# A change to a kernel

A Trainium2 kernel in raw Bass. Each change is traced through the code before it is run; then its result is given, and at the end why.

## The inputs

From the reference program:

~~~python
D_MODEL = 1024
BATCH = 1
SEQ = 512
DEPTH = 1
D_MIX = D_MODEL
D_MLSTM = D_MIX // 2
D_POOL = D_MIX - D_MLSTM
N_MLSTM_HEADS = 4
HEAD_DIM = D_MLSTM // N_MLSTM_HEADS
POOL_WINDOWS = (2, 4, 8, 16)
N_POOL_GROUPS = len(POOL_WINDOWS)
POOL_GROUP_DIM = D_POOL // N_POOL_GROUPS
N_DIRS = 2
N_GATE_COLS = N_DIRS * 2 * N_MLSTM_HEADS
D_IN_PROJ = 4 * D_MLSTM + N_GATE_COLS + D_POOL
D_FF = 4 * D_MODEL
CHUNK = 128
EPS = 1e-6
SSD_EXPAND = 2
D_INNER = SSD_EXPAND * D_MODEL
SSD_HEAD_DIM = 64
SSD_HEADS = D_INNER // SSD_HEAD_DIM
SSD_GROUPS = 4
SSD_HEADS_PER_GROUP = SSD_HEADS // SSD_GROUPS
SSD_STATE = 128
SSD_CONV = 4
SSD_CHUNK = 128
SSD_CONV_DIM = D_INNER + 2 * SSD_GROUPS * SSD_STATE
MLA_HEADS = 16
MLA_Q_LORA = 256
MLA_KV_LORA = 128
MLA_NOPE = 64
MLA_ROPE = 32
MLA_QK_DIM = MLA_NOPE + MLA_ROPE
MLA_V_DIM = 64
MLA_WIDTH = MLA_HEADS * MLA_V_DIM
ROPE_THETA = 10000.0
ATTN_Q_BLOCK = 128
D_FF_2 = 2816
FFN_CONV = 3
NORM_EPS = 1e-6
OFF_Z = D_INNER
def setup_inputs(seed=0):
    out = dict(first_inputs(seed))
    for name, value in second_inputs(seed + 1).items():
        if name != "x":
            out[name + "_2"] = value
    return out
def setup_inputs(seed=0):
    import zlib
    import numpy as np
    out = dict(_drawn_inputs(seed))
    spreads = {}
    factors = {'b_igate': 8.0,
     'g_head': 4.433,
     'norm_mix_g_2': 3.298,
     'conv_ssd_b_2': 4.123,
     'ssd_norm_g_2': 19.63,
     'q_a_norm_g_2': 8.0,
     'kv_a_norm_g_2': 8.0,
     'q_norm_g_2': 8.0,
     'k_norm_g_2': 8.0,
     'gate_b_2': 8.0,
     'norm_ffn_g_2': 11.54,
     'conv_ffn_b_2': 12.9,
     'd_skip_2': 42.096}
    for name, (base, spread) in spreads.items():
        noise = np.random.default_rng([zlib.crc32(name.encode()), seed]).standard_normal(out[name].shape)
        drawn = base * np.exp(spread * noise) if base else spread * noise
        out[name] = __import__('jax').numpy.asarray(drawn.astype(out[name].dtype))
    for name, factor in factors.items():
        out[name] = (out[name] * factor).astype(out[name].dtype)
    return out
~~~

## The kernel

This version passes the check below. Parts that the changes do not touch are left out, as marked.

~~~python
import numpy as np
import concourse.bass as bass
import concourse.mybir as mybir
P = 128
S = 512
D = 1024
KT = D // P
TOK = S // P
EPS = 1e-6
H1, DH = 4, 128
G1 = 36
WINDOWS = (2, 4, 8, 16)
# ... lines 13 to 37 left out
SLAB0, SLABS, FREED, PLACE, _freed, _freed_wide = {}, {}, {}, [], 0, 2
# ... lines 39 to 42 left out
        FREED[_name], _freed_wide = _freed_wide, _freed_wide + _n
    elif _name not in OWN_BANKS:
        FREED[_name], _freed = _freed, _freed + 2 * _n
# ... lines 46 to 48 left out
COLS, N_COLS = {}, 0
# ... lines 50 to 53 left out
    COLS[_name] = N_COLS
    N_COLS += _n
SH1, SC1, GT1, SH2, SC2, GT2 = (8 * n for n in range(6))
def build(nc, x_d, slabs_d, ada_d, cols_d, gate_w_d, pool_w_d, consts_d, inv_d, rope_d, qkg_d, out_d):
# ... lines 58 to 60 left out
    K = 1024
    def at(name, shape, dt, offset):
        return nc.alloc_sbuf_tensor_at(name, [P] + shape, dt, offset=base + offset)
# ... lines 64 to 68 left out
    h_hi, h_lo = h[:, 0:KT, :], h[:, KT:, :]
    A = 96 * K
    Z = A + 106 * K
    cols = at("cols", [N_COLS], f32, Z)
# ... lines 73 to 75 left out
    mask16_made = at("mask16_made", [2, P], bf16, A + 103 * K)
    ident16, causal16 = mask16[:, 0, :], mask16[:, 1, :]
# ... lines 78 to 84 stand in the diff
    kr_col = at("kr_col", [TOK, ROPE], f32, Z + 5312)
    sq = at("sq", [2, S], f32, A + 93 * K)
    rs = at("rs", [S], f32, A + 97 * K)
    t0 = at("t0", [S], f32, A + 99 * K)
    t1 = at("t1", [S], f32, A + 101 * K)
    UW = S + 2 * PAD
# ... lines 91 to 99 stand in the diff
    v1 = at("v1", [TOK, H1, DH + 1], f32, V1)
    u = at("u", [4, UW], f32, U)
    og = at("og", [4, S], f32, OG)
# ... lines 103 to 108 left out
    gw = at("gw", [KT, P], f32, A + 77 * K)
    gw_hi = at("gw_hi", [KT, P], f32r, A + 81 * K)
    gw_lo = at("gw_lo", [KT, P], f32r, A + 85 * K)
# ... lines 112 to 168 left out
    q_scale = at("q_scale", [2 * TOK, HU], f32, 15 * K + 512)
    stat = at("stat", [2, 3, HU], f32, 15 * K + 768)
# ... lines 171 to 176 stand in the diff
    pt = [at(f"pt_{n}", [1280], f32, (85, 90)[n] * K) for n in range(2)]
    mx = at("mx", [2, 3, TOK], f32, 95 * K + 768)
# ... lines 179 to 187 left out
    banks = [nc.alloc_psum_tensor(f"bank{n}", [P, S], f32) for n in range(8)]
    sems = {}
    def sem(name):
        if name not in sems:
            sems[name] = nc.alloc_semaphore(name)
        return sems[name]
# ... lines 194 to 202 left out
        def tell(self, ins, name, value):
            ins.then_inc(sem(name), 1)
            self.eng.wait_ge(sem(name), value)
# ... lines 206 to 222 left out
        first, wide = (P, a[:, 2 * P:]) if back else (7 * P, a[:, 0:8 * P])
# ... lines 224 to 235 left out
    first_banks, root_bank = [banks[n] for n in (4, 5)], banks[6]
# ... lines 237 to 248 left out
    block = nc.Block()
    with block:
# ... lines 251 to 263 stand in the diff
                if n == SLAB0["out"] + 1:
                    sp.wait_ge(sem("ada_used"), 3 * KT)
                    for k in range(0, KT, 4):
                        sp.dma_start(x[:, k:k + 4, :], x_d[:, k:k + 4, :]).then_inc(sem("x_in"), 16)
                if n == SLAB0["xbc"] + 1:
                    sp.wait_ge(sem("bank_free_wide"), FREED["ff2b"] + KT)
                    sp.dma_start(spill_x, x[:]).then_inc(sem("x_spilled"), 16)
                if n >= SLOTS:
                    sp.wait_ge(sem("tile_done"), 2 * (n - SLOTS) + 2)
                if n == SLAB0["mla"] + 3:
                    sp.wait_ge(sem("p3_made"), TOK * QH)
                    sp.wait_ge(sem("x_spilled"), 16)
                    for k in range(0, KT, 4):
                        sp.dma_start(x[:, k:k + 4, :], spill_x[:, k:k + 4, :]).then_inc(sem("x_back"), 16)
# ... lines 278 to 284 left out
            for m in range(KT):
                sp.wait_ge(sem("x_final"), m + 1)
                sp.dma_start(out_d[:, m, :], x[:, m, :]).then_inc(sem("out_sent"), 16)
            sp.wait_ge(sem("out_sent"), 16 * KT)
# ... lines 289 to 295 stand in the diff
                act.wait_ge(sem("tile_done"), 2 * SLAB0[name] + t + 1)
            def free(ins, name, t):
                do.tell(ins, "bank_free", FREED[name] + t + 1)
            def weight_head(n):
                act.wait_ge(sem(f"raw_in{n % SLOTS}"), 16 * (n // SLOTS) + 16)
# ... lines 301 to 332 stand in the diff
                    act.wait_ge(sem("h_scaled"), n)
                    src = (t0, t1)[k % 2]
                    if shift is None:
                        do.tell(fn(place[:, k, :], src[:], ACT.Copy), "h_head", n)
                    else:
                        do.tell(fn(place[:, k, :], src[:], ACT.Identity, bias=mod[:, shift + k:shift + k + 1]), "h_head", n)
            def unscaled_head(stage, m, place, gain_col, added):
                act.wait_ge(sem(added[0]), added[1] + m + 1)
# ... lines 341 to 377 stand in the diff
                free(fn(v1[:, 2 * m:2 * m + 2, 2 * c:2 * c + 2, 0:DH],
                        banks[m][:].rearrange("p (t h e) -> p t h e", t=2, h=2), ACT.Copy), name, m)
# ... lines 380 to 391 left out
            weight_head(4)
            query_key("q_1", 0)
# ... lines 394 to 399 stand in the diff
                act.wait_ge(sem("bc1_done"), n + 1)
# ... lines 401 to 409 left out
            for n in range(2 * H1):
# ... lines 411 to 418 left out
                        act.wait_ge(sem("ada_used"), 21)
# ... lines 420 to 428 left out
                if n == 3:
                    act.wait_ge(sem("ada_used"), 18)
# ... lines 431 to 441 left out
            for head in range(H1):
                act.wait_ge(sem("head_gated"), head + 1)
                do.tell(fn(y_hi[:, head, :], (t0, t1)[head % 2][:], ACT.Copy, scale=half_gain[:, head:head + 1]), "y_head", head + 1)
            for n in range(SLAB0["out"] + 2, SLAB0["out"] + 6):
# ... lines 446 to 452 stand in the diff
                    tile_ready(name, t)
# ... lines 454 to 456 left out
                    if t % 2:
                        weight_head(SLAB0[name] + t // 2 + 2)
                for n in range(8):
# ... lines 460 to 466 stand in the diff
            heads(3, place=h3_hi)
            root_copy(2)
            act.wait_ge(sem("bank_free"), FREED["misc"] + 2)
# ... lines 470 to 551 left out
                tile_ready("gates", t)
                if t == 0:
                    act.wait_ge(sem("bank_free"), FREED["gates"])
# ... lines 555 to 585 left out
            def unit_out(n):
                queries, c, tok = n < 8, n // 4 % 2, n % 4
                act.wait_ge(sem("heads_turned"), n + 1)
                for half in range(2):
                    h0 = 8 * c + 4 * half
                    ins = fn((q2 if queries else k2)[0:QK, h0:h0 + 4, P * tok:P * tok + P],
                             turned_banks(n)[half][0:QK, :].rearrange("p (h t) -> p h t", h=4), ACT.Copy,
                             scale=nope_gain if queries else 1.0)
# ... lines 594 to 634 left out
            for step in range(QH + 1):
                if step < QH:
# ... lines 637 to 639 left out
                    for i, lo, hi, used in spans(1):
                        act.wait_ge(sem("max_made"), TOK * hd + i + 1)
                        do.tell(fn(p3[hd % 2][:, used:used + hi], banks[i][:, 0:hi], ACT.Exp,
                                   scale=q_scale[:, TOK * (hd // HU) + i, hd % HU:hd % HU + 1],
                                   bias=mx[:, hd % 2, 1, i:i + 1], accum_out=mx[:, hd % 2, 2, i:i + 1]),
                                "p3_made", TOK * hd + i + 1)
                if step:
                    hd = step - 1
                    place = pt[hd % 2]
# ... lines 649 to 656 left out
            for n in range(8):
                weight_head(SLAB0["mla"] + n + 2)
# ... lines 659 to 665 stand in the diff
            act.wait_ge(sem("bank_free"), FREED["upa"] + 2)
            for name, pairs, down, rest in (("upa", range(16), "downa", 8), ("upb", range(16, UP_T), "downb", 2)):
                for pair in pairs:
                    if pair:
                        weight_head(SLAB0[name] + pair - pairs[0] + 2)
                        for m in range(2):
# ... lines 672 to 675 left out
                            free(fn(facc[:, m, :], up_banks[pair][m][:], ACT.Identity, scale=col("convf_w", TAPS_F * tile + TAPS_F - 1),
                                    bias=col("convf_b", tile)), name, t)
                    act.wait_ge(sem("fconv_done"), pair + 1)
                    do.tell(fn(fgate[:], facc[:, 0, :], ACT.Silu), "fgate_made", pair + 1)
                for n in range(rest):
                    weight_head(SLAB0[down] + n + 2)
# ... lines 682 to 688 stand in the diff
                dve.wait_ge(sem("w_head"), n + 1)
                part = slice(0, width(n))
                do.tell(dve.tensor_tensor(w_lo[:, n % SLOTS, part], raw[:, n % SLOTS, part], w_hi[:, n % SLOTS, part].bitcast(f32),
                                          ALU.subtract), "w_split", n + 1)
# ... lines 693 to 706 stand in the diff
                        between()
                    s = SLAB0[name] + (m if wide else m // 2)
                    dve.wait_ge(sem("tile_done"), 2 * s + (2 if wide else m % 2 + 1))
                    bank = banks[(2 if wide else 0) + m % 2]
                    if gate is None:
                        ins = dve.tensor_tensor(x[:, m, :], bank[:], x[:, m, :], ALU.add)
                    else:
                        ins = dve.scalar_tensor_tensor(x[:, m, :], bank[:], mod[:, gate + m:gate + m + 1], x[:, m, :],
                                                       ALU.mult, ALU.add)
                    free(ins, name, m, "bank_free_wide" if wide else "bank_free")
                    if total:
# ... lines 718 to 722 left out
                        else:
                            do(dve.tensor_tensor(square, x[:, m, :], x[:, m, :], ALU.mult))
                            if weighted is not None:
                                ins = dve.scalar_tensor_tensor(t0[:], square, weighted[:, m:m + 1], t0[:], ALU.mult, ALU.add)
# ... lines 727 to 730 left out
                            ins = dve.tensor_tensor(acc, acc, square, ALU.add)
# ... lines 732 to 735 left out
                    if unscaled is not None:
                        stage, place_hi, place_lo, gain_col = unscaled
                        first = KT * (stage - 3)
                        dve.wait_ge(sem("u_head"), first + m + 1)
                        do.tell(dve.scalar_tensor_tensor(place_lo[:, m, :], x[:, m, :], gain_col(m), place_hi[:, m, :].bitcast(f32),
                                                         ALU.mult, ALU.subtract), "u_ready", first + m + 1)
                    if (wide or m % 2) and not (total and m == KT - 1):
# ... lines 743 to 756 stand in the diff
                do(dve.tensor_tensor(mod[:, part].rearrange("p (i m) -> p i m", i=4), turned,
                                     cols[:, first:first + 16].rearrange("p (i m) -> p i m", i=4), ALU.add))
            def mod_gain(first, scale, name):
# ... lines 760 to 775 stand in the diff
                            "h_scaled", first + k + 1)
                scaled(0)
                for k in range(KT):
                    if k + 1 < KT:
                        scaled(k + 1)
                    dve.wait_ge(sem("h_head"), first + k + 1)
                    src, head = (t0, t1)[k % 2][:], place[0][:, k, :].bitcast(f32)
                    if shift is None:
                        ins = dve.tensor_tensor(place[1][:, k, :], src, head, ALU.subtract)
                    else:
                        ins = dve.scalar_tensor_tensor(place[1][:, k, :], src, mod[:, shift + k:shift + k + 1], head,
                                                       ALU.add, ALU.subtract)
                    do.tell(ins, "h_ready", first + k + 1)
                    if stage == 2 and k == 3:
                        weight_tail(slab + 1)
                if stage > 2:
                    weight_tail(slab + 2)
# ... lines 793 to 814 stand in the diff
            li, lf, r2, r3 = (rows[0:G1, n, :] for n in range(4))
# ... lines 816 to 844 left out
            do(dve.memset(pick1[:].bitcast(f32), 0.0))
# ... lines 846 to 852 stand in the diff
                place = p1[:, back, :]
# ... lines 854 to 861 left out
            def normalised(n):
# ... lines 863 to 872 left out
                for t in range(TOK):
                    out, num, scale = hm[:, t, head, :], halves[t // 2][:, t % 2, 0:DH], den_col[:, back, t:t + 1]
# ... lines 875 to 908 left out
            for head in range(H1):
                scale = head_scale[:, TOK * head:TOK * head + TOK].unsqueeze(2).to_broadcast([P, TOK, DH])
# ... lines 911 to 924 left out
            for head in range(H1):
                if head + 1 < H1:
                    head_gated(head + 1)
# ... lines 928 to 934 stand in the diff
                do(dve.memset(pick[:].bitcast(f32), 0.0))
# ... lines 936 to 946 left out
            for half, (up, down) in enumerate((("ff1a", "ff2a"), ("ff1b", "ff2b"))):
                for t in range(16):
                    dve.wait_ge(sem("bank_free"), FREED[up] + t + 1)
# ... lines 950 to 964 left out
            dve.wait_ge(sem("bank_free"), FREED["misc"] + 4)
# ... lines 966 to 988 left out
            def dt_weighted(n):
                quad, tok = n // 4, n % 4
                dve.wait_ge(sem("xs_turned"), n + 1)
                scale = dt_col[:, tok, 8 * quad:8 * quad + 8].unsqueeze(2).to_broadcast([P, 8, SSD_P])
# ... lines 993 to 996 left out
                dve.wait_ge(sem("bank_free"), FREED["xbc"] + n + 1)
# ... lines 998 to 1179 left out
            for step in range(QH + 2):
                if step < QH:
                    hd = step
                    for half in range(2):
                        totals = mx[:, hd % 2, 2, 2 * half:2 * half + 2]
# ... lines 1185 to 1213 left out
            for up, pairs in (("upa", range(16)), ("upb", range(16, UP_T))):
                for pair in pairs:
                    place = pair - pairs[0]
                    if pair:
                        weight_tail(SLAB0[up] + place + 2)
                    for m in range(2):
                        dve.wait_ge(sem("bank_free"), FREED[up] + 2 * place + m + 1)
# ... lines 1221 to 1225 left out
                        for tap in range(TAPS_F - 1):
                            ins = dve.scalar_tensor_tensor(acc, pad[:, tap:tap + S], col("convf_w", TAPS_F * tile + tap),
# ... lines 1228 to 1237 left out
            for m in range(KT):
# ... lines 1239 to 1241 left out
                if m in (1, 3):
                    weight_tail(SLAB0["downb"] + m // 2 + 2)
# ... lines 1244 to 1250 stand in the diff
            pool.wait_ge(sem("inv_in"), 16)
            for g, size in enumerate(WINDOWS):
                pool.wait_ge(sem("bank_free"), FREED["u"] + g + 1)
# ... lines 1254 to 1265 left out
            pool.wait_ge(sem("h_scaled"), 3 * KT)
# ... lines 1267 to 1273 left out
            for hd in range(QH):
                for i, lo, hi, used in spans(1):
                    if i % 2 == 0:
                        pool.wait_ge(sem("totals_inverted"), 2 * hd + i // 2 + 1)
                    part, total = p3[hd % 2][:, used:used + hi], mx[:, hd % 2, 2, i:i + 1]
# ... lines 1279 to 1285 stand in the diff
                return pe.matmul(out, w[1], a[0], start=False, stop=stop)
            def weights(slab, tile, n=1):
                part = slice(P * tile, P * (tile + n))
                return w_hi[:, slab % SLOTS, part], w_lo[:, slab % SLOTS, part]
            def product(name, hi, lo, kt=KT, slabs=None, stage=None, between=None, made=None):
                wide = name in WIDE
                bank0, which = (2, "bank_free_wide") if wide else (0, "bank_free")
                for n in range(SLABS[name]) if slabs is None else slabs:
# ... lines 1294 to 1296 left out
                    pe.wait_ge(sem("w_split"), slab + 1)
                    if n == 0 and stage is not None:
                        if FREED[name]:
                            pe.wait_ge(sem("bank_free"), FREED[name])
                        for k in range(KT):
                            pe.wait_ge(sem("h_ready"), KT * (stage - 1) + k + 1)
# ... lines 1303 to 1308 left out
                    for m in range(1 if wide else 2):
                        t = n if wide else 2 * n + m
                        if FREED[name] + t > 1:
                            pe.wait_ge(sem(which), FREED[name] + t - 1)
                        for k in range(kt):
                            if t == 0 and made is not None:
                                pe.wait_ge(sem(made[0]), made[1] + k + 1)
# ... lines 1316 to 1328 stand in the diff
                last.then_inc(sem("total_used"), 1)
            def spread(column, name):
                for t in range(TOK):
                    last = pe.matmul(root_bank[:, P * t:P * t + P], column[:, t:t + 1].to_broadcast([P, P]), ident, start=True, stop=True)
                last.then_inc(sem(name), 1)
            def spread_root(n):
                pe.wait_ge(sem("root_inverted"), n)
                spread(rs_col, "root_spread")
            def product_from_unscaled(name, u, h, stage, totals):
                slab = SLAB0[name]
                pe.wait_ge(sem("w_split"), slab + 1)
                for k in range(KT):
                    pe.wait_ge(sem("u_ready"), KT * (stage - 3) + k + 1)
# ... lines 1342 to 1348 left out
                pe.wait_ge(sem("w_split"), slab + 2)
                pe.wait_ge(sem("bank_free"), FREED[name])
                for k in range(KT):
                    pe.wait_ge(sem("h_ready"), KT * (stage - 1) + k + 1)
# ... lines 1353 to 1359 left out
            def mod_sums(third, bank):
                pe.wait_ge(sem("ada_used"), KT * (third + 1))
                for part in range(4):
                    last = pe.matmul(bank[32 * part:32 * part + 32, :], ones[:], ada_sum[third - 1][:, S * part:S * part + S],
# ... lines 1364 to 1378 stand in the diff
                pe.wait_ge(sem("w_split"), slab + 1)
                pe.wait_ge(sem("bank_free"), FREED[name] + t - 1)
                for k in range(KT):
                    last = three(banks[m][:], weights(slab, KT * m + k), (h_hi[:, k, :], h_lo[:, k, :]), k == 0, k == KT - 1)
                last.then_inc(sem("tile_done"), 1)
# ... lines 1384 to 1390 stand in the diff
                        last = three(banks[m][:, 256 * half:256 * half + 256], (h_hi[:, k, tok], h_lo[:, k, tok]),
                                     weights(slab, 2 * k, 2), k == 0, k == KT - 1)
# ... lines 1393 to 1418 stand in the diff
            pe.wait_ge(sem("gate_rows"), 1)
# ... lines 1420 to 1430 left out
            def pass_scores(n):
# ... lines 1432 to 1434 left out
                for j, lo, hi, used in paired(back):
                    bank, first = [(b, used - b0) for b, b0, b1 in score_rows(back) if b0 <= used < b1][0]
# ... lines 1437 to 1454 left out
            pe.wait_ge(sem("bank_free"), FREED["v_0"] + 2)
# ... lines 1456 to 1468 left out
                        pe.wait_ge(sem("bank_free"), FREED["k_1"] + 2)
# ... lines 1470 to 1490 left out
                pe.wait_ge(sem("w_split"), slab + 1)
# ... lines 1492 to 1496 left out
                    pe.wait_ge(sem("bank_free"), FREED["out"])
# ... lines 1498 to 1510 left out
                    pe.wait_ge(sem("bank_free"), FREED["out"] + 2 * n + m - 1)
# ... lines 1512 to 1563 left out
                        pe.wait_ge(sem("bank_free"), FREED["xbc"] + XS_T + BC_T)
# ... lines 1565 to 1573 left out
                pe.wait_ge(sem("w_split"), slab + 1)
                if pair != 1:
                    pe.wait_ge(sem("bank_free"), FREED["z"] + pair - 1)
# ... lines 1577 to 1581 left out
                pe.wait_ge(sem("w_split"), slab + 1)
                pe.wait_ge(sem("bank_free"), FREED["gates"] + t - 1)
# ... lines 1584 to 1639 left out
                pe.wait_ge(sem("w_split"), slab + 1)
                pe.wait_ge(sem("qn_made"), 3 if queries else 1)
                if n == 0:
                    pe.wait_ge(sem("bank_free"), FREED["gates"] + 16)
# ... lines 1644 to 1675 left out
                pe.wait_ge(sem("w_split"), SSD_AT[t] + 1)
# ... lines 1677 to 1729 left out
                    pe.wait_ge(sem("w_split"), slab + 1)
# ... lines 1731 to 1752 left out
                pe.wait_ge(sem("w_split"), slab + 1)
                pe.wait_ge(sem("bank_free"), FREED["mla"] + t - 1)
# ... lines 1755 to 1766 left out
                pe.wait_ge(sem("w_split"), slab + 1)
                if t >= 6:
                    pe.wait_ge(sem("bank_free"), FREED["upa"] + t - 5)
# ... lines 1770 to 1775 left out
            pe.wait_ge(sem("w_split"), down + 1)
# ... lines 1777 to 1780 left out
                        pe.wait_ge(sem("bank_free"), FREED["downb"] + m - 1)
# ... lines 1782 to 1849 left out
    cols = np.concatenate([by_name[name] for name in COLS], axis=1)
    ada = one["w_ada"].reshape(KT, P, 3, 2048).transpose(2, 0, 1, 3).reshape(3 * KT, P, 2048)
    x_t = f["x"][0].T.reshape(KT, P, S).transpose(1, 0, 2)
    at = np.arange(P)
# ... lines 1854 to 1872 left out
~~~

## The check

Each version is built for the chip and then run in the instruction-level simulator with its race detector on. The run must end, and the outputs must be finite and agree with the reference within bounds. A version can fail by a data race, a semaphore race, a deadlock, NaN or inf, wrong values, a read of memory that it has not written, or a refusal by the build. The simulator fills memory that was never written with NaN and refuses most reads of bytes that still belong to an earlier tile. The race detector takes semaphore waits and drains, with what follows from them, as order. Queue order serves between TensorE's matmuls and transposes, except in the row-tile case below; on another engine it does not order a compute instruction's write after an earlier compute instruction's read, whatever the distance. It also counts as data races, when nothing orders them, two engines on one PSUM bank and 32-partition quadrant, reads included; two matmuls from different row tiles of one tiling mode into one bank and quadrant; and two Pool instructions in which different Q7 cores both read or both write the same 16 partitions, the cores being counted from each operand's start partition. A wait on an engine's compute instruction covers its earlier compute instructions. Most reads of SBUF or PSUM bytes last written under another tensor's name are refused, padding included.

## Change 1, to the kernel above

~~~diff
--- before.py
+++ after.py
@@ -78,7 +78,7 @@
     mod = at("mod", [48], f32, Z + 3968)
     gain = at("gain", [16], f32, Z + 4160)
     small = at("small", [16], f32, Z + 4224)
-    eps, c_act = small[:, 0:1], small[:, 8:16]
+    eps, c_act, one_of_32 = small[:, 0:1], small[:, 8:16], small[:, 6:7]
     mean = at("mean", [P], f32, Z + 4288)
     ones = at("ones", [32], f32, Z + 4800)
     pick = at("pick", [32], f32r, Z + 4928)
@@ -91,9 +91,12 @@
     V1, U, OG, HM, P1 = (A + 16 * K, A + 16 * K + 8256, A + 24640 + 8448, A + 33088 + 8 * K, A + 33088 + 16 * K)
     SUM1, SUM2, TAIL = P1 + 10 * K, P1 + 18 * K, P1 + 26 * K
     X0, X1, INV = 0, 8 * K, A + 77 * K
-    ADA_AT = [A + n * 8 * K for n in range(7)] + [SUM2] + [OG, HM] + [X0, X1, OG, INV] * 2 + [X0, X1, OG, X0, X1, X0]
-    ADA_USER = {8: 5, 9: 6, 12: 8, 14: 10, 15: 11, 16: 12, 17: 13, 18: 14, 19: 15, 20: 16, 21: 18, 22: 19, 23: 21}
-    ada_chunk = [at(f"ada_chunk_{n}", [2048], f32, place) for n, place in enumerate(ADA_AT)]
+    ADA_AT = [None] * KT + [OG, HM] + [X0, X1, OG, INV] * 2 + [X0, X1, OG, X0, X1, X0]
+    ADA_USER = {8: 5, 9: 7, 12: 8, 14: 10, 15: 11, 16: 12, 17: 13, 18: 14, 19: 15, 20: 16, 21: 18, 22: 19, 23: 21}
+    ada_chunk = [at(f"ada_chunk_{n}", [2048], f32, place) if n >= KT else None for n, place in enumerate(ADA_AT)]
+    ada_pair = [at(f"ada_pair_{n}", [KT, 2, 2 * P], f32, A + 16 * K * n) for n in range(4)]
+    tile_rows = at("tile_rows", [2, 2 * P], f32, A + 93 * K)
+    first_sq = at("first_sq", [KT, S], f32, 80 * K)
     ada_sum = [at(f"ada_sum_{n}", [2048], f32, place) for n, place in enumerate((SUM1, SUM2))]
     mod_row = at("mod_row", [S], f32, TAIL)
     qk = at("qk", [8, S], f32, A)
@@ -171,6 +174,7 @@
     k_sum = small[:, 4:8]
     nope_gain = gain[0:QK, 0:1]
     eps_squared = small[:, 4:5]
+    first_root = kr_col[:, 0, 0:TOK]
     rs_x_col, rs_col = small[:, 8:8 + TOK], small[:, 12:12 + TOK]
     spill_x = nc.dram_tensor("spill_x", (P, KT, S), f32, kind="Internal").ap()
     p3 = [at(f"p3_{n}", [1280], f32, place) for n, place in enumerate((80 * K, A + 48 * K))]
@@ -251,13 +255,23 @@
         @block.sync
         def _(sp):
             sp.dma_start(cols[:], cols_d).then_inc(sem("cols_in"), 16)
-            for k in range(0, KT, 4):
-                sp.dma_start(x[:, k:k + 4, :], x_d[:, k:k + 4, :]).then_inc(sem("x_in"), 16)
+            sp.dma_start(x[:, 0:4, :], x_d[:, 0:4, :]).then_inc(sem("x_head_in"), 16)
+            sp.dma_start(x[:, 4:, :], x_d[:, 4:, :]).then_inc(sem("x_in"), 16)
             sp.dma_start(consts[:], consts_d).then_inc(sem("consts_in"), 16)
-            sp.dma_start(gw[:], gate_w_d).then_inc(sem("gate_w_in"), 16)
+            by_tile = ada_d[0:KT].rearrange("n p (s c) -> p n s c", s=2)
+            def ada_tiles(first, last, name):
+                place = ada_pair[first // 2][:, :, :, P * (first % 2):P * (first % 2) + P * (last - first)]
+                for part in range(2):
+                    sp.dma_start(place[:, :, part, :], by_tile[:, :, part, P * first:P * last]).then_inc(sem(name), 16)
+            ada_tiles(0, 1, "ada_in0")
             for n in range(N_SLABS):
                 if n == 1:
-                    sp.wait_ge(sem("ada_in6"), 16)
+                    ada_tiles(1, 2, "ada_in1")
+                    sp.dma_start(gw[:], gate_w_d).then_inc(sem("gate_w_in"), 16)
+                    ada_tiles(2, 4, "ada_in2")
+                if n == 2:
+                    ada_tiles(4, 6, "ada_in3")
+                    ada_tiles(6, 8, "ada_in4")
                 if n == 3:
                     sp.wait_ge(sem("gates_done"), 1)
                     sp.dma_start(pool_w[:], pool_w_d).then_inc(sem("pool_w_in"), 16)
@@ -289,7 +303,7 @@
         @block.scalar
         def _(act):
             do = Steps(act, "act_step")
-            n_sq, n_root = 0, 0
+            n_root = 1
             def fn(out, in_, f, **kw):
                 return act.activation(out, in_, f, **kw)
             def tile_ready(name, t):
@@ -301,32 +315,15 @@
                 if n >= SLOTS:
                     act.wait_ge(sem("tile_done"), 2 * (n - SLOTS) + 2)
                 do.tell(fn(w_hi[:, n % SLOTS, 0:width(n)], raw[:, n % SLOTS, 0:width(n)], ACT.Copy), "w_head", n + 1)
-            def squares(tiles, buf):
-                nonlocal n_sq
-                for tile in tiles:
-                    if n_sq >= 2:
-                        act.wait_ge(sem("sq_used"), n_sq - 1)
-                    n_sq += 1
-                    do.tell(fn(buf[:, (n_sq - 1) % 2, :], tile, ACT.Square), "sq_ready", n_sq)
-            def root(buf, totals=None, floor=eps):
+            def root(totals, floor=eps):
                 nonlocal n_root
-                if totals is None:
-                    act.wait_ge(sem("sq_used"), n_sq)
-                else:
-                    act.wait_ge(sem("total_used"), totals)
-                if n_root:
-                    act.wait_ge(sem("root_used"), n_root)
+                act.wait_ge(sem("total_used"), totals)
+                act.wait_ge(sem("root_used"), n_root)
                 n_root += 1
-                if totals is None:
-                    do.tell(fn(buf[:], banks[7][:], ACT.Sqrt, bias=floor), "root_ready", n_root)
-                else:
-                    do.tell(fn(rs_col, banks[7][:, 0:TOK], ACT.Sqrt, bias=floor), "root_ready", n_root)
+                do.tell(fn(rs_col, banks[7][:, 0:TOK], ACT.Sqrt, bias=floor), "root_ready", n_root)
             def root_copy(n):
                 act.wait_ge(sem("root_spread"), n)
                 do.tell(fn(rs[:], root_bank[:], ACT.Copy), "root_copied", n - 1)
-            def norm():
-                squares([x[:, k, :] for k in range(KT)], sq)
-                root(rs)
             def heads(stage, shift=None, place=h_hi):
                 for k in range(KT):
                     n = KT * (stage - 1) + k + 1
@@ -341,37 +338,49 @@
                 do.tell(fn(place[:, m, :], x[:, m, :], ACT.Copy, scale=gain_col), "u_head", KT * (stage - 3) + m + 1)
             def ada_load(n):
                 act.dma_start(ada_chunk[n][:], ada_d[n, :, :]).then_inc(sem(f"ada_in{n % 12}"), 16)
-            for n in range(KT):
-                ada_load(n)
             act.wait_ge(sem("cols_in"), 16)
             act.wait_ge(sem("set"), 1)
             do.tell(fn(c_act, cols[:, COLS["c"]:COLS["c"] + KT], ACT.Silu), "c_ready", 1)
-            act.wait_ge(sem("x_in"), 32)
-            norm()
+            for k in range(KT):
+                act.wait_ge(sem("x_head_in" if k < 4 else "x_in"), 16)
+                do.tell(fn(first_sq[:, k, :], x[:, k, :], ACT.Square), "first_squared", k + 1)
+            def tile_copy(j):
+                act.wait_ge(sem("ada_rows"), j + 1)
+                do.tell(fn(tile_rows[:, j % 2, :], banks[(4, 7)[j % 2]][:, 0:2 * P], ACT.Copy), "ada_copied", j + 1)
+            def first_head(k):
+                act.wait_ge(sem("h_scaled"), k + 1)
+                do.tell(fn(h_hi[:, k, :], (t0, t1)[k % 2][:], ACT.Identity, bias=mod[:, SH1 + k:SH1 + k + 1]), "h_head", k + 1)
+            tile_copy(0)
+            act.wait_ge(sem("first_summed"), 1)
+            do.tell(fn(first_root, banks[5][:, 0:TOK], ACT.Sqrt, bias=eps), "root_ready", 1)
             weight_head(0)
+            tile_copy(1)
+            for j in range(0, KT, 2):
+                if j:
+                    tile_copy(j)
+                    tile_copy(j + 1)
+                first_head(j)
+                first_head(j + 1)
+                if j == 2:
+                    weight_head(1)
             def mod_copy(third, bank):
-                act.wait_ge(sem("mod_rows"), third) if third else act.wait_ge(sem("ada_used"), KT)
-                do.tell(fn(mod_row[:], bank[:], ACT.Copy), "mod_row", third + 1)
+                act.wait_ge(sem("mod_rows"), third)
+                do.tell(fn(mod_row[:], bank[:], ACT.Copy), "mod_row", third)
             def ada_refill(first, last):
                 for n in range(first, last):
                     if n in ADA_USER:
                         act.wait_ge(sem("ada_used"), ADA_USER[n] + 1)
                     ada_load(n)
-            mod_copy(0, banks[4])
-            ada_refill(KT, KT + 2)
-            heads(1, SH1)
-            ada_refill(KT + 2, KT + 4)
-            for n in range(1, 3):
-                weight_head(n)
+            ada_refill(KT, KT + 4)
+            weight_head(2)
             act.wait_ge(sem("gates_done"), 1)
             do(fn(rows[0:G1, 0, :], banks[5][0:G1, :], ACT.Identity, bias=col("gate_bias", 0, 0, G1)))
             do.tell(fn(rows[0:G1, 1, :], banks[5][64:64 + G1, :], ACT.Identity, bias=col("gate_bias", 0, 64, G1)),
                     "gates_biased", 1)
-            ada_refill(KT + 4, KT + 6)
             def query_key(name, t):
                 first = 4 * (name[0] == "k") + 2 * int(name[2])
                 tile_ready(name, t)
-                free(fn(qk[:, first + t, :], banks[t][:], ACT.Copy, scale=1.0 if first >= 4 else DH ** -0.5), name, t)
+                free(fn(qk[:, first + t, :], banks[2 + t if name == "k_0" else t][:], ACT.Copy, scale=1.0 if first >= 4 else DH ** -0.5), name, t)
             def value(name, m):
                 c = int(name[2])
                 tile_ready(name, m)
@@ -394,6 +403,7 @@
             act.wait_ge(sem("a_turned"), 1)
             do(fn(a_col[:], banks[6][:, 0:TOK * G1].rearrange("p (t g) -> p t g", t=TOK), ACT.Copy))
             do.tell(fn(floor_col[:], banks[7][:, 0:TOK * G1].rearrange("p (t g) -> p t g", t=TOK), ACT.Exp), "cols_made", 1)
+            ada_refill(KT + 4, KT + 6)
             def exponentials1(n):
                 head, back = n // 2, n % 2
                 r = 32 * back + head
@@ -446,7 +456,7 @@
                 weight_head(n)
                 if n == SLAB0["out"] + 3:
                     mod_copy(2, banks[5])
-            root(rs, totals=1)
+            root(1)
             heads(2, SH2)
             for half, name in enumerate(("ff1a", "ff1b")):
                 for t in range(16):
@@ -460,7 +470,7 @@
                     weight_head(SLAB0[name.replace("1", "2")] + n + 2)
                     if name == "ff1b":
                         unscaled_head(3, n, h_hi, gain[:, n:n + 1], ("bank_free_wide", FREED["ff2b"]))
-            root(rs, totals=2, floor=eps_squared)
+            root(2, floor=eps_squared)
             act.wait_ge(sem("total_used"), 3)
             do.tell(fn(rs_x_col, banks[2][:, 0:TOK], ACT.Sqrt, bias=eps), "x_root", 1)
             weight_head(SLAB0["xbc"])
@@ -659,7 +669,7 @@
                 if n >= 4:
                     for m in (2 * n - 8, 2 * n - 7):
                         unscaled_head(4, m, u4_hi, col("g_ffn2", m), ("bank_free", FREED["wo"]))
-            root(rs, totals=4)
+            root(4)
             weight_head(SLAB0["upa"] + 2)
             heads(4)
             root_copy(3)
@@ -682,7 +692,7 @@
         @block.vector
         def _(dve):
             do = Steps(dve, "dve_step")
-            n_root = 0
+            n_root = 1
             def free(ins, name, t, which="bank_free"):
                 do.tell(ins, which, FREED[name] + t + 1)
             def weight_tail(n):
@@ -693,14 +703,11 @@
             def split(hi, lo, src):
                 do(dve.tensor_copy(hi, src))
                 return dve.tensor_tensor(lo, src, hi.bitcast(f32), ALU.subtract)
-            def inverse_root(buf):
+            def inverse_root():
                 nonlocal n_root
                 n_root += 1
                 dve.wait_ge(sem("root_ready"), n_root)
-                if n_root == 1:
-                    do(dve.reciprocal(buf[:], buf[:]))
-                else:
-                    do.tell(dve.reciprocal(rs_col, rs_col), "root_inverted", n_root - 1)
+                do.tell(dve.reciprocal(rs_col, rs_col), "root_inverted", n_root - 1)
             def add_to_x(name, gate=None, wide=False, total=0, between=None, weighted=None, unscaled=None):
                 for m in range(KT):
                     if between is not None and m == 7:
@@ -743,14 +750,14 @@
                         weight_tail(s + 2)
             def add_chunk(n):
                 acc = ada_sum[n // KT - 1][:]
-                dve.wait_ge(sem(f"ada_in{n % 12}"), 16 * (n // 12) + 16)
+                dve.wait_ge(sem(f"ada_in{n % 12}"), 48 if 12 <= n < 17 else 32 if n >= 20 else 16)
                 if n % KT == 0:
                     ins = dve.tensor_scalar(acc, ada_chunk[n][:], c_act[:, 0:1], None, ALU.mult)
                 else:
                     ins = dve.scalar_tensor_tensor(acc, ada_chunk[n][:], c_act[:, n % KT:n % KT + 1], acc, ALU.mult, ALU.add)
                 do.tell(ins, "ada_used", n + 1)
             def mod_third(third):
-                dve.wait_ge(sem("mod_done"), third + 1)
+                dve.wait_ge(sem("mod_done"), third)
                 part = slice(16 * third, 16 * third + 16)
                 first = COLS["b_ada"] + 16 * third
                 turned = banks[5 if third == 2 else 4][:].rearrange("p (m i r) -> p i m r", m=4, i=4)[:, :, :, 0]
@@ -760,16 +767,14 @@
                 do(dve.scalar_tensor_tensor(gain[:, first:first + KT], mod[:, scale:scale + KT], 1.0,
                                             cols[:, COLS[name]:COLS[name] + KT], ALU.add, ALU.mult))
             def modulated(stage, scale, shift=None, place=(h_hi, h_lo), slab=None):
-                spread = rs
-                if stage > 1:
-                    inverse_root(rs)
-                    if stage == 3:
-                        dve.wait_ge(sem("x_root"), 1)
-                        do(dve.reciprocal(rs_x_col, rs_x_col))
-                    if stage > 2:
-                        weight_tail(slab + 1)
-                    dve.wait_ge(sem("root_spread"), n_root - 1)
-                    spread = root_bank
+                inverse_root()
+                if stage == 3:
+                    dve.wait_ge(sem("x_root"), 1)
+                    do(dve.reciprocal(rs_x_col, rs_x_col))
+                if stage > 2:
+                    weight_tail(slab + 1)
+                dve.wait_ge(sem("root_spread"), n_root - 1)
+                spread = root_bank
                 first = KT * (stage - 1)
                 def scaled(k):
                     do.tell(dve.scalar_tensor_tensor((t0, t1)[k % 2][:], x[:, k, :], scale(k), spread[:], ALU.mult, ALU.mult),
@@ -793,22 +798,58 @@
                 do.tell(dve.tensor_copy(small[:, 2:3], small[:, 0:1]), "root_used", n_root)
             do(dve.memset(small[:], EPS))
             do(dve.memset(eps_squared, EPS * EPS))
+            do(dve.memset(one_of_32, 1.0 / 32))
             do(dve.memset(ones[:], 1.0))
             do.tell(dve.memset(mean[:], 1.0 / D), "set", 1)
             for n in range(2):
                 do.tell(dve.memset(small[:, 3:4], 0.0), "bank_free_wide", n + 1)
-            dve.wait_ge(sem("gate_w_in"), 16)
-            do.tell(split(gw_hi[:], gw_lo[:], gw[:]), "gate_w_split", 1)
-            inverse_root(rs)
+            dve.wait_ge(sem("first_squared"), 2)
+            do(dve.tensor_tensor(rs[:], first_sq[:, 0, :], first_sq[:, 1, :], ALU.add))
+            for k in range(2, KT):
+                dve.wait_ge(sem("first_squared"), k + 1)
+                ins = dve.tensor_tensor(rs[:], rs[:], first_sq[:, k, :], ALU.add)
+                if k < KT - 1:
+                    do(ins)
+                else:
+                    do.tell(ins, "first_total", 1)
+            def modulation(j):
+                dve.wait_ge(sem("ada_used"), j + 1)
+                by_part = [a.rearrange("p (s k) -> p s k", s=2)[:, :, at_k:at_k + 1]
+                           for a, at_k in ((mod[:, 0:16], j), (banks[(4, 7)[j % 2]][:, 2 * P:2 * P + 2], 0),
+                                           (cols[:, COLS["b_ada"]:COLS["b_ada"] + 16], j))]
+                do(dve.tensor_tensor(by_part[0], by_part[1], by_part[2], ALU.add))
+                do.tell(dve.scalar_tensor_tensor(gain[:, j:j + 1], mod[:, SC1 + j:SC1 + j + 1], 1.0,
+                                                 cols[:, COLS["g_mix"] + j:COLS["g_mix"] + j + 1], ALU.add, ALU.mult),
+                        "tile_modulated", j + 1)
+            def first_scaled(k):
+                do.tell(dve.scalar_tensor_tensor((t0, t1)[k % 2][:], x[:, k, :], gain[:, k:k + 1], root_bank[:], ALU.mult, ALU.mult),
+                        "h_scaled", k + 1)
+            def first_tail(k):
+                dve.wait_ge(sem("h_head"), k + 1)
+                do.tell(dve.scalar_tensor_tensor(h_lo[:, k, :], (t0, t1)[k % 2][:], mod[:, SH1 + k:SH1 + k + 1],
+                                                 h_hi[:, k, :].bitcast(f32), ALU.add, ALU.subtract), "h_ready", k + 1)
+            modulation(0)
+            dve.wait_ge(sem("root_ready"), 1)
+            do.tell(dve.reciprocal(first_root, first_root), "first_inverted", 1)
             weight_tail(0)
-            mod_third(0)
-            mod_gain(0, SC1, "g_mix")
-            modulated(1, lambda k: gain[:, k:k + 1], SH1)
+            modulation(1)
+            dve.wait_ge(sem("first_spread"), 1)
+            for j in range(0, KT, 2):
+                if j:
+                    modulation(j)
+                    modulation(j + 1)
+                first_scaled(j)
+                first_scaled(j + 1)
+                first_tail(j)
+                first_tail(j + 1)
+                if j == 0:
+                    dve.wait_ge(sem("gate_w_in"), 16)
+                    do.tell(split(gw_hi[:], gw_lo[:], gw[:]), "gate_w_split", 1)
+                if j == 2:
+                    weight_tail(1)
+            do.tell(dve.tensor_copy(small[:, 2:3], small[:, 0:1]), "root_used", 1)
             do(dve.memset(row_parts[:].bitcast(f32), 0.0))
-            for n in range(1, 3):
-                weight_tail(n)
-            for n in range(KT, KT + 2):
-                add_chunk(n)
+            weight_tail(2)
             do.tell(dve.memset(v1[:, :, :, DH:DH + 1], 1.0), "v1_ones", 1)
             do(dve.tensor_scalar(half_gain[:], cols[:, COLS["g_head"]:COLS["g_head"] + H1], 0.5, None, ALU.mult))
             dve.wait_ge(sem("gates_biased"), 1)
@@ -846,7 +887,7 @@
             do(dve.tensor_copy(pick1[0:G1, :], ident[0:G1, 0:G1]))
             do.tell(dve.tensor_copy(pick1[64:64 + G1, :], ident[64:64 + G1, 64:64 + G1]), "gate_rows", 1)
             weight_tail(4)
-            for n in range(KT + 2, KT + 4):
+            for n in range(KT, KT + 4):
                 add_chunk(n)
             def weighted(n):
                 head, back = n // 2, n % 2
@@ -928,7 +969,7 @@
                 head_tail(head)
             weight_tail(SLAB0["out"] + 1)
             mod_third(1)
-            dve.wait_ge(sem("x_in"), 64)
+            dve.wait_ge(sem("x_in"), 48)
             def last_third():
                 mod_third(2)
                 mod_gain(8, SC2, "g_ffn")
@@ -1244,7 +1285,7 @@
         @block.gpsimd
         def _(pool):
             do = Steps(pool, "pool_step")
-            pool.wait_ge(sem("ada_used"), 5)
+            pool.wait_ge(sem("ada_used"), 6)
             do.tell(pool.memset(u[:], 0.0), "u_zeroed", 1)
             pool.wait_ge(sem("h_scaled"), KT)
             do(pool.memset(win[:], 0.0))
@@ -1279,7 +1320,6 @@
                     pool.tensor_scalar(part, part, total, 1.0, ALU.mult, ALU.mult).then_inc(sem("p3_scaled"), 1)
         @block.tensor
         def _(pe):
-            n_sq = 0
             def three(out, w, a, start, stop):
                 pe.matmul(out, w[0], a[0], start=start, stop=False)
                 pe.matmul(out, w[0], a[1], start=False, stop=False)
@@ -1316,13 +1356,6 @@
                             last = three(banks[bank0 + t % 2][:], weights(slab, (16 if wide else KT) * m + k),
                                          (hi[:, k, :], lo[:, k, :]), k == 0, k == kt - 1)
                         last.then_inc(sem("tile_done"), 2 if wide else 1)
-            def sum_squares(n, buf, bank=banks[7]):
-                nonlocal n_sq
-                for k in range(n):
-                    pe.wait_ge(sem("sq_ready"), n_sq + 1)
-                    pe.matmul(bank[:], mean[:], buf[:, n_sq % 2, :], start=k == 0, stop=k == n - 1)\
-                      .then_inc(sem("sq_used"), 1)
-                    n_sq += 1
             def column_totals(squares, bank=banks[7]):
                 for t in range(TOK):
                     last = pe.matmul(bank[:, t:t + 1], squares[:, P * t:P * t + P], mean[:, 0:1], start=True, stop=True)
@@ -1364,15 +1397,24 @@
                                      start=True, stop=True)
                 last.then_inc(sem("mod_rows"), 1)
             def mod_turn(third, bank):
-                pe.wait_ge(sem("mod_row"), third + 1)
+                pe.wait_ge(sem("mod_row"), third)
                 for m in range(4):
                     last = pe.transpose(bank[:, P * m:P * m + P], mod_row[:, P * m:P * m + P], ident)
                 last.then_inc(sem("mod_done"), 1)
-            def mod_chunk(n):
-                pe.wait_ge(sem(f"ada_in{n}"), 16)
-                for part in range(4):
-                    last = pe.matmul(banks[4][32 * part:32 * part + 32, :], c_act[:, n:n + 1].to_broadcast([P, 32]),
-                                     ada_chunk[n][:, S * part:S * part + S], start=n == 0, stop=n == KT - 1)
+            def rows_of_tile(j):
+                pe.wait_ge(sem(f"ada_in{j if j < 2 else j // 2 + 1}"), 32)
+                if j >= 2:
+                    pe.wait_ge(sem("tile_modulated"), j - 1)
+                for n in range(KT):
+                    place = banks[(4, 7)[j % 2]][32 * (n % 4):32 * (n % 4) + 32, 0:2 * P].rearrange("p (s c) -> p s c", s=2)
+                    last = pe.matmul(place, c_act[:, n:n + 1].to_broadcast([P, 32]),
+                                     ada_pair[j // 2][:, n, :, P * (j % 2):P * (j % 2) + P], start=n < 4, stop=n >= 4)
+                last.then_inc(sem("ada_rows"), 1)
+            def turn_rows(j):
+                pe.wait_ge(sem("ada_copied"), j + 1)
+                for part in range(2):
+                    last = pe.matmul(banks[(4, 7)[j % 2]][:, 2 * P + part:2 * P + part + 1], tile_rows[:, j % 2, P * part:P * part + P],
+                                     one_of_32, start=True, stop=True)
                 last.then_inc(sem("ada_used"), 1)
             def tile(name, t):
                 slab, m = SLAB0[name] + t // 2, t % 2
@@ -1384,7 +1426,7 @@
             def value_tile(name, m):
                 slab = SLAB0[name]
                 pe.wait_ge(sem("w_split"), slab + 1)
-                pe.wait_ge(sem("bank_free"), FREED[name] + m - 1)
+                pe.wait_ge(sem("bank_free"), FREED["q_0"] + m + 1 if name == "v_0" else FREED[name] + m - 1)
                 for half in range(2):
                     tok = slice(P * (2 * m + half), P * (2 * m + half + 1))
                     for k in range(KT):
@@ -1393,26 +1435,48 @@
                 last.then_inc(sem("tile_done"), 1)
             pe.wait_ge(sem("set"), 1)
             pe.wait_ge(sem("c_ready"), 1)
-            for n in range(2):
-                mod_chunk(n)
-            sum_squares(KT, sq)
-            for n in range(2, KT):
-                mod_chunk(n)
+            rows_of_tile(0)
+            turn_rows(0)
+            pe.wait_ge(sem("first_total"), 1)
+            for t in range(TOK):
+                last = pe.matmul(banks[5][:, t:t + 1], rs[:, P * t:P * t + P], mean[:, 0:1], start=True, stop=True)
+            last.then_inc(sem("first_summed"), 1)
+            rows_of_tile(1)
+            turn_rows(1)
             pe.wait_ge(sem("consts_in"), 16)
-            mod_turn(0, banks[4])
-            pe.wait_ge(sem("gate_w_split"), 1)
-            pe.wait_ge(sem("w_split"), 1)
-            for k in range(KT):
+            pe.wait_ge(sem("first_inverted"), 1)
+            spread(first_root, "first_spread")
+            def gates_step(k):
+                last = three(banks[5][:], (gw_hi[:, k, :], gw_lo[:, k, :]), (h_hi[:, k, :], h_lo[:, k, :]), k == 0, k == KT - 1)
+                if k == KT - 1:
+                    last.then_inc(sem("gates_done"), 1)
+            def first_step(slab, k):
+                if k == 0:
+                    pe.wait_ge(sem("w_split"), slab + 1)
                 pe.wait_ge(sem("h_ready"), k + 1)
-                gates = three(banks[5][:], (gw_hi[:, k, :], gw_lo[:, k, :]), (h_hi[:, k, :], h_lo[:, k, :]), k == 0, k == KT - 1)
-                if k == KT - 1:
-                    gates.then_inc(sem("gates_done"), 1)
                 for m in range(2):
-                    last = three(banks[m][:], weights(0, KT * m + k), (h_hi[:, k, :], h_lo[:, k, :]), k == 0, k == KT - 1)
+                    last = three(banks[2 * slab + m][:], weights(slab, KT * m + k), (h_hi[:, k, :], h_lo[:, k, :]), k == 0, k == KT - 1)
                     if k == KT - 1:
                         last.then_inc(sem("tile_done"), 1)
-            for t in range(2):
-                tile("k_0", t)
+            first_step(0, 0)
+            first_step(0, 1)
+            for j in (2, 4, 6):
+                rows_of_tile(j)
+                if j == 2:
+                    pe.wait_ge(sem("gate_w_split"), 1)
+                gates_step(j - 2)
+                turn_rows(j)
+                rows_of_tile(j + 1)
+                gates_step(j - 1)
+                turn_rows(j + 1)
+                for k in {2: (), 4: (0, 1, 2, 3), 6: (4, 5)}[j]:
+                    first_step(1, k)
+                first_step(0, j)
+                first_step(0, j + 1)
+            gates_step(6)
+            gates_step(7)
+            first_step(1, 6)
+            first_step(1, 7)
             for m in range(2):
                 value_tile("v_0", m)
             tile("q_1", 0)
~~~

### Trace

1. Hunks in diff order.
- `small`: new `one_of_32 = small[:, 6:7]`.
- ADA map: chunks 0..7 are dropped. `ada_pair` 0..3 lie at A+16K*n, `tile_rows` at A+93K, `first_sq` at 80K. `ADA_USER[9]` goes from 6 to 7.
- `first_root` is a view of `kr_col`.
- Sync: `x_head_in`/`x_in`, tile loads on `ada_in0..4`, gate weights moved to n == 1.
- ACT: squares, `tile_copy` (banks 4, 7), square root from bank 5, heads per tile, refills moved, k_0 read from banks 2 and 3. `root` loses its first form.
- DVE: chunk wait values, `mod_third`, sum into `rs`, `modulation`, scaled/tail pairs, `x_in` 48.
- Pool: `ada_used` 6.
- PE: `rows_of_tile`, `turn_rows`, sums in bank 5, spread in bank 6, interleaved gates (bank 5), slab 0 (banks 0, 1), slab 1 (banks 2, 3), and a new v_0 wait.

2. Loads. `by_tile` is [P, 8, 2, 1024]. For tiles 2..3 the destination part is [P, 8, 256], as is the source part. A pair holds 8*2*256*4 = 16384 bytes, so the four cover A..A+64K, below `gw` at A+77K. Each of `ada_in0..4` gets two DMAs, 32. `j if j < 2 else j // 2 + 1` gives 0,1,2,2,3,3,4,4. Each wait asks for the full 32, which the Trainium skill's page on DMA requires before data counts as landed.

3. Later counts on those semaphores. Chunks 12..16 bring `ada_in0..4` to 48. Chunks 17..19 bring 5..7 to 16. Chunks 8..11 give 16 on 8..11, and 20..23 give 32. The expression yields exactly 48 for 12..16, 16 for 17..19 and 32 from 20. Chunk 12 is issued after `ada_used` 9, hence after PE's early waits. The counts close.

4. Does Sync block a load that slab 0 needs? At n == 2 tiles 4..7 are issued before `sp.wait_ge(sem("tile_done"), ...)`, so slab 0 can finish. No cycle there.

5. Arithmetic of a tile. For n = 0..3, start writes quadrant n; for n = 4..7 the same quadrants accumulate. The zero region is bank by quadrant, so the starts do not disturb one another. Each quadrant carries 32 equal rows. `turn_rows` contracts 128 partitions with 1/32: 32*(q0+q1+q2+q3)/32. Shift j is part 0 and scale j is part 1, landing in `mod[j]` and `mod[8+j]`, which matches SH1 = 0 and SC1 = 8. `one_of_32` is memset after the whole of `small`, before `set`. The values are right.

6. Bank 4 and 7 reuse. rows(0) gives `ada_rows` 1, ACT copies, `ada_copied` 1, PE turns, `ada_used` 1, DVE reads columns 256 and 257 and tells `tile_modulated` 1. rows(2) waits `tile_modulated` 1; rows(7) waits 6, which is tile 5 in bank 7. `turn_rows` with start clears bits only after the copy. Could `tile_copy(2)` overwrite `tile_rows[:, 0]` under turn(0)? It waits for `ada_rows` 3, and PE issued turn(0) before rows(2); the wait covers earlier TensorE work. Closed.

7. First norm. ACT squares tile k after `x_head_in` or `x_in`; DVE sums after `first_squared`, reaching 8. PE waits `first_total`, writes four columns of bank 5, ACT takes the root into `first_root`, DVE inverts, PE spreads into bank 6 after `consts_in`. Gates overwrite bank 5 only after PE waited `first_inverted`, which follows ACT's read. Mean squares per token are in partition p, column t; multiplying by `ident` returns them along the row. Correct.

8. Does `first_sq` at 80K..96K meet another live buffer? The placement of `raw`, `w_hi` and `w_lo` is left out. On the printed lines DVE reads all eight tiles before `weight_tail(0)`, and ACT makes `weight_head(0)` only after `first_summed`. Either weight copy there would be ordered; only `raw` would clash, and no printed line places it there. It stays a residual risk, as do the bytes of `kr_col` at Z+5312.

9. Walk of the engines. ACT: squares, copy 0, root, head 0, copy 1, then head of tile 0 on `h_scaled` 1. DVE: `modulation(0)`, inverse, tail 0, `modulation(1)` on `ada_used` 2, spread, scaled 0 and 1, tails 0 and 1, gate split. PE: steps 0 and 1, rows(2), gates(0) after `gate_w_split`, turn(2) on `ada_copied` 3, rows(3), turn(3), then steps 2 and 3. ACT's copies 2 and 3 need only `ada_rows` 3 and 4. At j = 4 slab 1 needs `w_split` 2, and ACT's `weight_head(1)` and DVE's `weight_tail(1)` follow tiles 2 and 3, needing nothing from PE's j = 4. The last round is alike: steps (0,6), (0,7), gates 6, 7, then (1,6), (1,7). No cycle.

10. `gates_step` has no `h_ready` wait. Gates 0, 1 follow slab 0 steps 0, 1; gates 2, 3 follow steps 2, 3; gates 4, 5 likewise; 6, 7 follow steps 6, 7. Each k was waited for. `t0`/`t1` reuse is covered by `h_head` waits and DVE's own told steps.

11. Banks 0..3. Slab 0 tells `tile_done` 2, slab 1 tells 4. v_0 tile m waits `FREED["q_0"] + m + 1`, the release of bank m. k_0 is read from banks 2 and 3. Could later PE work enter bank 2 early? `tile("q_1", 0)` waits for the first v_0 release, and ACT's `free` counts place k_0's releases below it, before PE's `gate_rows` work. Closed.

12. Memory reuse. Chunk 8 at A+33088 overlaps pair 2, tiles 4 and 5: wait 6. Chunk 9 spans A+41280..A+49472, crossing pair 3 at A+49152: wait 8, hence the 7. Chunks 10 and 11 lie on x; ACT has waited `h_scaled` 8. `u` ends at A+33088, touching pairs 1 and 2: Pool waits 6. `v1` and SUM1 are written by DVE after `ada_used` 8. Chunk 13 on `gw`/`gw_hi` comes after `gates_done`.

13. Moved refill. ACT waits `ada_used` 9 for chunk 12 after `cols_made`. DVE adds chunk 8 after `weight_tail(4)`, whose head ACT issued earlier, and chunks 8..11 are already requested. No cycle in the printed lines.

14. Renumbering. Both `n_root` begin at 1: stage 2 uses `root_ready` 2 and `root_inverted` 1, and ACT's `root_used` 1 is told by DVE. `mod_rows`, `mod_row` and `mod_done` are 1 and 2 for thirds 1 and 2. `x_in` gets 16, then 32 more: 48.

15. Weighing. No certain fault was met. The riskiest access is chunk 9 over the last tile pair, closed by `ADA_USER` 9: 7, a wait for `ada_used` 8. The unseen placements in step 8 are the remaining doubt. The forecast is a pass.

Verdict before the run: it passes the check (chance of passing: 85 in 100).

### Result

The version passed the check. It also gave the right result on a Trainium2 chip.

## Why change 1 passed

A near version failed with a semaphore race:

~~~text
SemaphoreRace: Activation (I-495) waits for semaphore $101 x_in >= 16, which can be met by SP (I-191) (incremented it to 16) and also by SP (I-192) (incremented it to 32): on hardware the wait may pass after either.
~~~

From that version to this one:

~~~diff
--- before.py
+++ after.py
@@ -256,6 +256,6 @@
         def _(sp):
             sp.dma_start(cols[:], cols_d).then_inc(sem("cols_in"), 16)
-            for k in range(0, KT, 4):
-                sp.dma_start(x[:, k:k + 4, :], x_d[:, k:k + 4, :]).then_inc(sem("x_in"), 16)
+            sp.dma_start(x[:, 0:4, :], x_d[:, 0:4, :]).then_inc(sem("x_head_in"), 16)
+            sp.dma_start(x[:, 4:, :], x_d[:, 4:, :]).then_inc(sem("x_in"), 16)
             sp.dma_start(consts[:], consts_d).then_inc(sem("consts_in"), 16)
             by_tile = ada_d[0:KT].rearrange("n p (s c) -> p n s c", s=2)
@@ -343,5 +343,5 @@
             do.tell(fn(c_act, cols[:, COLS["c"]:COLS["c"] + KT], ACT.Silu), "c_ready", 1)
             for k in range(KT):
-                act.wait_ge(sem("x_in"), 16 if k < 4 else 32)
+                act.wait_ge(sem("x_head_in" if k < 4 else "x_in"), 16)
                 do.tell(fn(first_sq[:, k, :], x[:, k, :], ACT.Square), "first_squared", k + 1)
             def tile_copy(j):
@@ -970,5 +970,5 @@
             weight_tail(SLAB0["out"] + 1)
             mod_third(1)
-            dve.wait_ge(sem("x_in"), 64)
+            dve.wait_ge(sem("x_in"), 48)
             def last_third():
                 mod_third(2)
~~~

The change squares each tile of `x` as soon as its half has landed, so ACT waits on each of two loads that Sync issues back to back. The passing version names them apart: `x[:, 0:4, :]` raises `x_head_in` and `x[:, 4:, :]` raises `x_in`. ACT waits for 16 on one for k < 4 and 16 on the other for k of 4 or more. Each wait needs the one load's full count.

The near version put both loads on `x_in` and waited `16 if k < 4 else 32`. Its message names that wait: Activation (I-495) at `x_in >= 16` can be met by SP (I-191) or SP (I-192). The rule is in the message and in the Trainium skill's DMA page: completions from two DMAs in flight on one semaphore can mix, so an intermediate count proves neither has landed. The kernel before the change also shared `x_in`, but waited first for 32, the full sum of both, and later for 64, the full sum with the two reloads.

The later wait follows the split. One initial load gives 16 and the reload after `ada_used` 24 adds two of 16, so DVE waits for 48.

The other tight place is chunk 9, at A+41280 to A+49472. It crosses into the last pair at A+49152, and `9: 7` makes ACT wait for `ada_used` 8.

The trace in hindsight. The forecast was right. Step 12 closes the buffer reuse, with chunk 9 ending 320 bytes inside the last pair, and step 2 shows that each `ada_in0..4` wait asks for the full 32 of its two loads. Steps 7 and 14 name the two `x` semaphores and count 48, but never ask why the halves need separate names, which is the point the near version broke. Step 11 rested on the order of the `FREED` values, and step 8 on placements, in left-out lines. The pass settles both doubts for the simulator's check; the correct chip result was reported separately.

To carry over. When a wait for all of several DMAs is changed into waits for single ones, check that each increment a wait does not count is on another semaphore, or is ordered after that wait or after the increments it counts, and recount every later wait on the old name.
